# A change to a kernel

A Trainium2 kernel in raw Bass. Each change is traced through the code before it is run; then its result is given, and at the end why.

## The inputs

From the reference program:

~~~python
D_MODEL = 1024
BATCH = 1
SEQ = 256
DEPTH = 2
GRID_W = 64
CTX_LEN = 256
N_MIXERS = 2
N_A_LAYERS = (DEPTH + 1) // 2
N_B_LAYERS = DEPTH // 2
D_FF = 2816
N_MOD = 9
EPS = 1e-6
ROPE_BASE = 10000.0
Q_BLOCK = 128
NEG_INF = -1e30
A_HEADS = 8
A_HEAD_DIM = 64
A_V_DIM = 2 * A_HEAD_DIM
A_QKV_COLS = 3 * A_HEADS * A_V_DIM
A_WIDTH = A_HEADS * A_V_DIM
B_Q_HEADS = 16
B_KV_HEADS = 4
B_HEAD_DIM = 64
B_GROUP = B_Q_HEADS // B_KV_HEADS
B_QKV_COLS = (B_Q_HEADS + 2 * B_KV_HEADS) * B_HEAD_DIM
B_WIDTH = B_Q_HEADS * B_HEAD_DIM
WINDOW = 128
BAND_BLOCK = 128
HEAD_DIM = 64
NORM_EPS = 1e-6
RWKV_HEADS = 8
RWKV_WIDTH = RWKV_HEADS * HEAD_DIM
RWKV_DECAY_RANK = 64
RWKV_ICLR_RANK = 64
RWKV_GATE_RANK = 128
RWKV_GN_EPS = 64e-5
NSA_Q_HEADS = 8
NSA_KV_GROUPS = 2
NSA_CMP_LEN = 32
NSA_CMP_STRIDE = 16
NSA_CMP_HIDDEN = 256
NSA_SEL_BLOCK = 64
NSA_SEL_TOPN = 16
NSA_WINDOW = 512
NSA_FORCE_SCORE = 1e9
SWA_Q_HEADS = 8
SWA_KV_HEADS = 2
SWA_WINDOW = 128
REL_BUCKETS = 32
PEER_HEADS = 8
def setup_inputs(seed=0):
    out = dict(first_inputs(seed))
    for name, value in second_inputs(seed + 1).items():
        if name != "x":
            out[name + "_2"] = value
    return out
def setup_inputs(seed=0):
    import zlib
    import numpy as np
    out = dict(_drawn_inputs(seed))
    spreads = {}
    factors = {'b_q_gain': 6.371,
     'b_k_gain': 6.087,
     'b_sink': 8.0,
     'ln2_w_2': 3.203,
     'lnf_w_2': 2.844,
     'rwkv_k_k_2': 4.841,
     'rwkv_ln_w_2': 4.67,
     'rwkv_ln_b_2': 4.17,
     'nsa_pe_k_2': 7.796,
     'swa_sinks_2': 7.122}
    for name, (base, spread) in spreads.items():
        noise = np.random.default_rng([zlib.crc32(name.encode()), seed]).standard_normal(out[name].shape)
        drawn = base * np.exp(spread * noise) if base else spread * noise
        out[name] = __import__('jax').numpy.asarray(drawn.astype(out[name].dtype))
    for name, factor in factors.items():
        out[name] = (out[name] * factor).astype(out[name].dtype)
    return out
~~~

## The kernel

This version passes the check below. Parts that the changes do not touch are left out, as marked.

~~~python
import math
from contextlib import ExitStack
import numpy as np
import concourse.bass as bass
from concourse import mybir
P = 128
F32 = mybir.dt.float32
F32R = mybir.dt.float32r
U32 = mybir.dt.uint32
I32 = mybir.dt.int32
ALU = mybir.AluOpType
ACT = mybir.ActivationFunctionType
AX = mybir.AxisListType.X
D = 1024
DC = D // P
LAT, CTX = 256, 256
TOK = LAT + CTX
# ... lines 18 to 24 left out
A_HEADS = 8
LAM_INIT = 0.8 - 0.6 * math.exp(0.0)
# ... lines 27 to 30 left out
CH = 64
# ... lines 32 to 57 left out
    def add(name, layer, row, col, width=1):
# ... lines 59 to 164 left out
    at, out = 0, {}
# ... lines 166 to 174 left out
LEVELS = 6
# ... lines 176 to 190 left out
        at, w = CONST_AT[name]
# ... lines 192 to 241 left out
    def __init__(self, sem, unit=1):
        self.sem, self.unit, self.seen = sem, unit, {}
    def due(self, eng, n=1):
        self.seen[id(eng)] = self.seen.get(id(eng), 0) + n
        return self.unit * self.seen[id(eng)]
class Ring:
    def __init__(self, full, free, bufs):
        self.full, self.free, self.bufs = full, free, bufs
        self.claimed, self.taken = 0, 0
    def given_back(self, n=1):
        return max(self.claimed + n - len(self.bufs), 0)
    def filled(self, n=1):
        return self.taken + n
    def coming(self):
        return self.bufs[self.claimed % len(self.bufs)]
    def claim(self):
        self.claimed += 1
        return self.bufs[(self.claimed - 1) % len(self.bufs)]
    def take(self):
        self.taken += 1
        return self.bufs[(self.taken - 1) % len(self.bufs)]
def model_kernel(nc, wstream, adastream, adafirst, cond, cond_cols, vecs, consts, onehots, tokens, peer_uv, out):
    ctx = ExitStack()
    with ctx:
        def sem(name):
            return ctx.enter_context(nc.semaphore(name))
        def sb(name, shape, dt=F32):
            return ctx.enter_context(nc.sbuf_tensor(name, shape, dt))
# ... lines 270 to 282 left out
        small = sb("small", [P, 64])
        mini = sb("mini", [P, 784])
        with ExitStack() as split:
            def part(name, *shape):
                return split.enter_context(nc.sbuf_tensor(name, [P, *shape], F32R))
# ... lines 288 to 298 left out
        ps = ctx.enter_context(nc.psum_tensor("ps", [P, 8, 512], F32))
        def const(name, i=0, w=None):
            at, width = CONST_AT[name]
            w = w or width
            return cst[:, at + i * w:at + (i + 1) * w]
        def v(name, i=0, w=1):
            at = VEC_AT[name][0] + i
            return vec[:, at:at + w]
        ident, ones, bones = const("ident"), const("ones"), const("bones")
# ... lines 308 to 350 left out
        D_ = ring("psd", [ps[:, i, :] for i in range(4)])
        A_ = ring("psa", [ps[:, 4 + i, :] for i in range(4)])
# ... lines 353 to 357 left out
        class Stepper:
# ... lines 359 to 362 left out
            def mark(self, ins):
                self.n += 1
                ins.then_inc(self.chain, 1)
                return self.n
            def reached(self, n):
                self.eng.wait_ge(self.chain, n)
# ... lines 369 to 409 left out
            def mm(o, lhsT, rhs, start=True, stop=True, inc=None, **kw):
                ins = pe.matmul(o, lhsT, rhs, start=start, stop=stop, **kw)
                if inc is not None:
                    ins.then_inc(inc, 1)
                elif W.used and not start:
                    ins.then_inc(aside_used, 1)
                    W.used -= 1
                elif W.owed and not start:
                    ins.then_inc(w_free, 1)
                    W.owed -= 1
                return ins
            return mm
        def pe_project(pe, W, mm, name, l, cols, T, ring_of, src, parts_ready=False):
# ... lines 423 to 437 left out
        def act_part(act, k, T, sq=hT):
            act.wait_ge(res_ready.sem, res_ready.due(act))
            act.activation(sq[:, k, 0:T], xT[:, k, 0:T], ACT.Square).then_inc(part_ready.sem, 1)
        def dve_part(dve, step, k, T, sq=hT, total=None):
# ... lines 442 to 454 left out
        def pe_parts(pe, mm, T, idle=0):
# ... lines 456 to 470 left out
        def load_ln_exp(act):
            act.preload_act_table_set("natural_log_exp_and_others")
# ... lines 473 to 496 left out
        def dve_residual(dve, step, m, l, which, T, last, nxt=None):
# ... lines 498 to 506 left out
            for r in range(T // LAT):
                seg = xT[:, m, r * LAT:(r + 1) * LAT]
                ins = dve.scalar_tensor_tensor(out=seg, in0=bank[:, r * LAT:(r + 1) * LAT],
# ... lines 510 to 530 left out
        h_hi_ready = signal("h_hi_ready")
        raw_ready = signal("raw_ready")
        def groups_of(name, layer, cols, col=0):
            first = PLAN.index((name, layer, 0, col, 1))
# ... lines 535 to 587 left out
            def mm(self, o, pairs, start, stop, inc):
                for i, (a, b) in enumerate(pairs):
                    ins = self.pe.matmul(o, a, b, start=start and i == 0, stop=stop and i == len(pairs) - 1)
                if inc is not None:
                    ins.then_inc(inc, 1)
                elif self.owed and not start:
                    ins.then_inc(split_ring.free, 1)
                    self.owed -= 1
# ... lines 596 to 605 left out
        def pe_by_chunk(pe, SW, columns, T, key, before=lambda k: None, amid=lambda k: None, behind=lambda k: None):
# ... lines 607 to 628 left out
        def pe_split_project(pe, SW, name, cols, T, r, abreast=0, before=lambda k: None):
            if abreast:
                pe.wait_ge(r.free, r.given_back(abreast))
                pe_by_chunk(pe, SW, [(c, r, r.claim()) for c in cols[:abreast]], T, lambda k, c: (name, 0, k * P, c),
                            before)
            for c in cols[abreast:]:
                pe.wait_ge(r.free, r.given_back())
                bank = r.claim()
                for k in range(DC):
                    SW.mm(bank[:, 0:T], three(SW.next(name, 0, k * P, c), h_parts(k, 0, T)), k == 0, k == DC - 1,
                          r.full if k == DC - 1 else None)
# ... lines 640 to 726 left out
        def act_first_norm(act, step, groups, T):
# ... lines 728 to 732 left out
            def tokens(k):
                act.wait_ge(xn_ready.sem, xn_ready.due(act))
                act.wait_ge(mod_set, k + 1)
                step(modulate(act, 0, 0, T, k))
                act.activation(h_hi[:, k, 0:T], hT[:, k, 0:T], ACT.Copy).then_inc(h_hi_ready.sem, 1)
# ... lines 738 to 760 left out
        def dve_split_norm(dve, step, groups, l, sub, T, abreast=False):
            weights = SplitLo(dve, step, groups, BEGUN, BEGUN)
            dve.wait_ge(rstd_ready.sem, rstd_ready.due(dve))
            for k in range(DC + 2):
# ... lines 765 to 768 left out
                if k >= 2:
                    j = k - 2
                    dve.wait_ge(h_hi_ready.sem, h_hi_ready.due(dve))
                    for r in range(T // LAT):
                        seg = slice(r * LAT, (r + 1) * LAT)
                        ins = dve.scalar_tensor_tensor(out=h_lo[:, j, seg], in0=hT[:, j, seg],
# ... lines 775 to 786 left out
        def pe_ffn(pe, W, mm, which, l, T, idle=0, first=False):
            SW = SplitWeights(pe, W)
# ... lines 789 to 827 left out
        def act_ffn(act, step, which, l, sub, T, following, first=False):
# ... lines 829 to 862 left out
        def dve_ffn(dve, step, which, l, sub, T, following, ada=(), nxt=None, first=False):
# ... lines 864 to 896 left out
        oT = hT
# ... lines 898 to 903 left out
        O_ = Carve(SPLIT_END)
        sqo_ring = ring("sqo", [O_(TOK) for _ in range(2)])
        rso_ring = ring("rso", [O_(TOK) for _ in range(2)])
        def pe_sum(pe, mm, T):
            pe.wait_ge(sqh_ring.full, sqh_ring.filled())
            sq = sqh_ring.take()
            pe.wait_ge(A_.free, A_.given_back())
            mm(A_.claim()[:, 0:T], bones, sq[:, 0:T]).then_inc(A_.full, 1)
        def pe_rot(pe, mm):
# ... lines 913 to 915 left out
            mm(D_.claim()[:, 0:LAT], const("rot"), qn).then_inc(D_.full, 1)
        def act_squared(act, step, T):
# ... lines 918 to 921 left out
            raw, sq = raw_ring.claim(), sqh_ring.claim()
            act.activation(raw[:, 0:T], bank[:, 0:T], ACT.Copy).then_inc(raw_ring.full, 1)
# ... lines 924 to 959 left out
        def pe_a_qkv(pe, W, mm):
            SW = SplitWeights(pe, W)
# ... lines 962 to 980 left out
            banks = four_banks()
            values(1, range(1), banks)
            pe_sum(pe, mm, TOK)
            values(1, range(1, DC), banks)
# ... lines 985 to 987 left out
        def act_a_qkv(act, step):
# ... lines 989 to 995 left out
            act_root(act, step, TOK)
            weights.ahead()
            assert not weights.left
# ... lines 999 to 1005 stand in the diff
                    dve.wait_ge(D_.full, D_.filled())
                    bank = D_.take()
                    dve.tensor_copy(vA[:, t, half * 512:(half + 1) * 512], bank).then_inc(D_.free, 1)
# ... lines 1009 to 1038 left out
        A_UNITS = [(h, q) for q in range(4) for h in range(A_HEADS)]
        LAG = 3
# ... lines 1041 to 1055 left out
        SA, SB, SN = Attention("a"), Attention("b"), Attention("n")
        def keys_of(q):
            return (0, TOK) if q < QT else (LAT, TOK)
        def pe_a_attend(pe, W, mm):
            n = len(A_UNITS)
            for i in range(n + LAG + 1):
                if i < n:
                    h, q = A_UNITS[i]
                    k0, k1 = keys_of(q)
                    if i >= 2:
                        pe.wait_ge(SA.raised, i - 1)
                    s = a_banks[i % 2]
                    for c in range(2):
                        r = slice(c * HD, (c + 1) * HD)
                        mm(s[:, c, 0:k1 - k0], qT[r, h, q * P:(q + 1) * P], kT[r, h, k0:k1],
                           inc=SA.scored if c else None)
                if LAG <= i < n + LAG:
# ... lines 1073 to 1075 left out
                    pe.wait_ge(SA.even, u + 1)
                    for j in range((k1 - k0) // P):
                        ins = pe.transpose(t[:, j * P:(j + 1) * P], a[:, j * P:(j + 1) * P], ident)
                    ins.then_inc(SA.turned, 1)
                if i > LAG:
                    u = i - LAG - 1
                    h, q = A_UNITS[u]
                    k0, k1 = keys_of(q)
                    t, o = turned[u % 4], value_banks[u % 2]
                    pe.wait_ge(SA.kept, u + 1)
                    if u >= 2:
                        pe.wait_ge(SA.stored, u - 1)
                    nk = (k1 - k0) // P
# ... lines 1089 to 1110 stand in the diff
                    u = i - LAG
                    k0, k1 = keys_of(A_UNITS[u][1])
                    w = k1 - k0
                    act.wait_ge(SA.turned, u + 1)
                    act.activation(turned[u % 4][:, 0:w // P, :],
                                   turn_banks[u % 2][:, 0:w].rearrange("p (a b) -> p a b", b=P),
                                   ACT.Copy).then_inc(SA.kept, 1)
                if i < n:
                    k0, k1 = keys_of(A_UNITS[i][1])
                    w = k1 - k0
                    act.wait_ge(SA.peaked, i + 1)
                    for c in range(2):
# ... lines 1123 to 1132 stand in the diff
                if i < n:
                    k0, k1 = keys_of(A_UNITS[i][1])
                    dve.wait_ge(SA.scored, i + 1)
                    dve.tensor_reduce(nmax[:, i % 8, :], a_banks[i % 2][:, :, 0:k1 - k0], AX, ALU.max,
                                      negate=True).then_inc(SA.peaked, 1)
                if 1 <= i < n + 1:
                    u = i - 1
                    rs = rsum[:, u % 8, :]
                    dve.wait_ge(SA.raised, u + 1)
                    dve.reciprocal(rs, rs).then_inc(a_inverse, 1)
                if i >= LAG + 2:
                    x = i - LAG - 2
                    h, q = A_UNITS[x]
                    dve.wait_ge(SA.valued, x + 1)
                    dve.tensor_copy(oT[:, h, q * P:(q + 1) * P], value_banks[x % 2][:, 0:P]).then_inc(SA.stored, 1)
                if 2 <= i < n + 2:
                    u = i - 2
                    k0, k1 = keys_of(A_UNITS[u][1])
# ... lines 1151 to 1153 left out
                    dve.scalar_tensor_tensor(out=a[:, 0:w], in0=p[:, 0, 0:w], scalar=rs[:, 0:1], in1=p[:, 1, 0:w],
                                             op0=ALU.mult, op1=ALU.add).then_inc(SA.even, 1)
        a_inverse, a_scaled = sem("a_inverse"), sem("a_scaled")
        def pool_a_attend(pool):
            for u, (h, q) in enumerate(A_UNITS):
                k0, k1 = keys_of(q)
                p, rs = a_probs[u % 3][:, 1, 0:k1 - k0], rsum[:, u % 8, :]
                pool.wait_ge(a_inverse, u + 1)
# ... lines 1162 to 1174 stand in the diff
                    act_rsqrt(act, step, r, bank, 1.0 / P, eps)
# ... lines 1176 to 1187 stand in the diff
                if m:
                    act_part(act, m - 1, TOK)
            act_part(act, DC - 1, TOK)
# ... lines 1191 to 1196 stand in the diff
                    r = rso_ring.take()
                    step(dve.scalar_tensor_tensor(out=oT[:, h, :], in0=oT[:, h, :], scalar=small[:, 1:2], in1=r,
                                                  op0=ALU.mult, op1=ALU.mult))
                    dve.sem_inc(rso_ring.free, 1)
                    dve.sem_inc(raw_ready.sem, 1)
                if h >= 1:
                    dve.wait_ge(h_hi_ready.sem, h_hi_ready.due(dve))
                    dve.tensor_tensor(h_lo[:, h - 1, :], oT[:, h - 1, :], h_hi[:, h - 1, :].bitcast(F32),
# ... lines 1205 to 1228 left out
        def pe_b_qkv(pe, W, mm):
            SW = SplitWeights(pe, W)
# ... lines 1231 to 1255 left out
            banks = [D_.claim() for _ in range(4)]
# ... lines 1257 to 1348 left out
        def dve_b_attend(dve, step):
            step(dve.tensor_scalar(sink_neg, v("b_sink", 0, B_HEADS), -1.0, None, ALU.mult))
            n = len(B_PAIRS)
            for i in range(n + LAG + 2):
# ... lines 1353 to 1361 left out
                if i >= LAG + 2:
# ... lines 1363 to 1365 left out
                    dve.tensor_copy(oB[:, ux, qx * P:(qx + 1) * P], value_banks[x % 2][:, 0:P]).then_inc(SB.stored, 1)
# ... lines 1367 to 1419 left out
        def copy_out(dve, dst, w):
            dve.wait_ge(D_.full, D_.filled())
            bank = D_.take()
            dve.tensor_copy(dst, bank[:, 0:w]).then_inc(D_.free, 1)
        def slot(n, k=1):
            return arena[:, B0 + n * 1024:B0 + (n + k) * 1024]
        def fm(n):
            return slot(n).rearrange("p (m t) -> p m t", t=LAT)
# ... lines 1428 to 1432 left out
        rt, kt, at_, bt = pcum, pinv, pprev, iclr
        vtok, atok, btok, ktok = (slot(n).rearrange("p (t f) -> p t f", t=2) for n in (15, 11, 0, 1))
        utok = slot(7).rearrange("p (t f) -> p t f", t=2)
        xat = slot(4).rearrange("p (m t f) -> p m t f", m=4, t=2)
        lrb, lrk = (slot(n, 2).rearrange("p (t h f) -> p t h f", t=2, h=8) for n in (5, 13))
        by_chunk = [slot(16 + n // 4)[:, (n % 4) * 256:(n % 4 + 1) * 256].rearrange("p (u j) -> p u j", j=CH)
                    for n in range(24)]
        LT, LAK, X, XT, LTL, Y = ([by_chunk[4 * i:4 * i + 2], by_chunk[4 * i + 2:4 * i + 4]] for i in range(6))
# ... lines 1441 to 1448 stand in the diff
        mix_ready = signal("mix_ready")
        late_ready = signal("late_ready")
        level_ready, turned_ready = signal("level_ready"), signal("turned_ready")
        act_ready = signal("act_ready")
# ... lines 1453 to 1456 left out
        def pe_rwkv_in(pe, W, mm, l):
# ... lines 1458 to 1466 left out
            pe.wait_ge(act_ready.sem, act_ready.due(pe))
# ... lines 1468 to 1473 left out
            pe.wait_ge(mix_ready.sem, mix_ready.due(pe))
# ... lines 1475 to 1479 left out
            pe.wait_ge(mix_ready.sem, mix_ready.due(pe))
# ... lines 1481 to 1483 left out
        def act_rwkv_in(act, step, l):
# ... lines 1485 to 1487 left out
            act.sem_inc(act_ready.sem, 1)
            for m in range(RC):
                for dst, bias in ((ld, "w0"), (iclr, "a0")):
                    act.wait_ge(A_.full, A_.filled())
                    bank = A_.take()
                    act.activation(dst[:, m], bank[:, 0:LAT], ACT.Sigmoid, bias=v(bias, l * RC + m)).then_inc(A_.free, 1)
            for m in range(RC):
                act.wait_ge(A_.full, A_.filled())
                bank = A_.take()
                act.activation(gate[:, m], bank[:, 0:LAT], ACT.Copy).then_inc(A_.free, 1)
# ... lines 1498 to 1513 left out
        def dve_rwkv_in(dve, step, l):
# ... lines 1515 to 1535 left out
            dve.sem_inc(mix_ready.sem, 1)
# ... lines 1537 to 1555 left out
            dve.sem_inc(mix_ready.sem, 1)
# ... lines 1557 to 1560 left out
            step(dve.tensor_tensor(bt, iclr, pinv, ALU.mult))
            mix(10)
            step(dve.scalar_tensor_tensor(out=at_, in0=kk, scalar=-1.0, in1=pprev, op0=ALU.mult, op1=ALU.mult))
            step(dve.tensor_copy(p_end, pcum[:, :, CH - 1::CH]))
            mix(11)
            for m in range(RC):
# ... lines 1567 to 1573 stand in the diff
                for u in range(4):
                    for c in range(2):
# ... lines 1576 to 1581 stand in the diff
                bank = ring_of.claim()
                for u in range(4):
                    for c, r in enumerate(ROWS):
                        mm(bank[r, u * CH:(u + 1) * CH], a[r, u, :], b(u, c, r), inc=ring_of.full if u == 3 and c else None)
            def tokens(src):
                for t in range(2):
                    pe.wait_ge(A_.free, A_.given_back())
                    bank = A_.claim()
# ... lines 1590 to 1638 stand in the diff
                    for g in range(2):
                        f = slice((2 * u + g) * HD, (2 * u + g + 1) * HD)
                        for c, r in enumerate(ROWS):
                            mm(banks[c][ROWS[g], u * CH:(u + 1) * CH], atok[r, t, f], XT[t][g][r, u, :],
                               inc=A_.full if u == 3 and g else None)
            for t, g in CHAINS:
                pe.wait_ge(act_ready.sem, act_ready.due(pe))
                by_rows(A_, XT[t][g], lambda u, c, r: W1[t][g][r, u, :])
        def act_rwkv_core(act, step, l):
            def tokens(dst):
                for t in range(2):
                    act.wait_ge(A_.full, A_.filled())
                    bank = A_.take()
                    act.activation(dst[:, t], bank, ACT.Copy).then_inc(A_.free, 1)
            def rows_out(dst, ready=None):
                act.wait_ge(A_.full, A_.filled())
                bank = A_.take()
                ins = act.activation(dst, bank[:, 0:4 * CH].rearrange("p (u j) -> p u j", j=CH), ACT.Copy)
                if ready:
                    step(ins)
                    act.sem_inc(A_.free, 1)
# ... lines 1660 to 1674 stand in the diff
                for c in range(2):
                    act.wait_ge(A_.full, A_.filled())
                    bank = A_.take()
                    act.activation(xat[:, :, t, c * CH:(c + 1) * CH],
                                   bank[:, 0:4 * CH].rearrange("p (u j) -> p u j", j=CH), ACT.Copy).then_inc(A_.free, 1)
            for t, g in CHAINS:
                rows_out(by_group(utok, t)[:, :, g, :])
        def dve_rwkv_core(dve, step, l):
            def four(ap):
# ... lines 1684 to 1692 stand in the diff
                return dve.tensor_tensor(
                    dst.rearrange("p u (c j) -> p u c j", j=CH),
                    rows_of(D_.take()).unsqueeze(2).to_broadcast(wide),
                    const(mask).rearrange("p (c j) -> p c j", j=CH).unsqueeze(1).to_broadcast(wide), ALU.mult)
            def added(t, g):
                dve.wait_ge(D_.full, D_.filled())
# ... lines 1699 to 1733 stand in the diff
        gn_ring = ring("gn", [ps[:, 4], ps[:, 5]])
        N_ = ring("nsa_p", [ps[:, 6], ps[:, 7]])
        NSA_COLS = [*range(IN["nq"], IN["nvs"], P), IN["nkw"]]
# ... lines 1737 to 1739 left out
        def pe_rwkv_out(pe, W, mm, l):
# ... lines 1741 to 1750 left out
            for c in range(LAT // CH):
                t, r = c // 2, ROWS[c % 2]
                if c:
                    pe.wait_ge(mix_ready.sem, mix_ready.due(pe))
                    pe.wait_ge(D_.free, D_.given_back(2))
                    banks = [D_.claim() for _ in range(2)]
                    for u in range(4):
                        for g, q in enumerate(ROWS):
                            mm(banks[g][r, u * HD:(u + 1) * HD], xat[q, u, t, r], state[c - 1][q, u, :],
                               inc=D_.full if u == 3 else None)
                    project(CHAIN_STEPS)
                if c < LAT // CH - 1:
                    if c:
                        pe.wait_ge(mix_ready.sem, mix_ready.due(pe))
# ... lines 1765 to 1773 left out
            pe.wait_ge(mix_ready.sem, mix_ready.due(pe))
            banks = y_banks_of[l] = []
# ... lines 1776 to 1790 left out
            for m in range(RC):
                pe.wait_ge(mix_ready.sem, mix_ready.due(pe))
                mm(banks[m][:, LAT:2 * LAT], const("centre"), y_[:, m], inc=centred.sem)
            project(6)
            for m in range(RC):
                pe.wait_ge(act_ready.sem, act_ready.due(pe))
# ... lines 1797 to 1891 left out
        K_ = ring("nsa_k", [ps[:, 4 + i, :] for i in range(3)])
# ... lines 1893 to 1899 left out
        def pe_nsa_in(pe, W, mm, l):
# ... lines 1901 to 1910 left out
            def folded(n):
# ... lines 1912 to 1914 left out
                for h in range(2):
                    mm(bank[:, h * 30:(h + 1) * 30], hid_parts[:, n, h * P:(h + 1) * P], const("fold"),
                       inc=K_.full if h else None)
# ... lines 1918 to 1942 left out
            banks = [D_.claim() for _ in range(2)]
# ... lines 1944 to 1974 left out
        def dve_offsets(dve, step, l, n):
# ... lines 1976 to 1978 left out
            banks = [D_.take()[:, 0:LAT].rearrange("p (c l x) -> p c l x", l=8, x=2) for _ in range(2)]
            for par in range(2):
                r = slice(par * HD, (par + 1) * HD)
                for a in range(2):
                    pos = v(("pe_k", "pe_v")[n], l * 16 + a * 8, 8)[r, :]
                    for g in range(2):
                        o = zpe[r, n, a * 8:(a + 1) * 8, g, 0:N_CMP].rearrange("p l c -> p c l")
                        ins = dve.tensor_tensor(o, banks[g][r, a:a + N_CMP, :, par],
# ... lines 1987 to 2009 left out
        def pe_cmp_swa(pe, W, mm, l):
            pe.wait_ge(kcmp_ready.sem, kcmp_ready.due(pe))
            for q in range(QT):
                pe.wait_ge(D_.free, D_.given_back(2))
                banks = [D_.claim() for _ in range(2)]
# ... lines 2015 to 2028 left out
            banks = [D_.claim() for _ in range(2)]
# ... lines 2030 to 2050 left out
        def dve_cmp_swa(dve, step):
# ... lines 2052 to 2056 left out
            for q in range(QT):
                mask = const("cmp", q, N_CMP).unsqueeze(1).to_broadcast([P, 4, N_CMP])
# ... lines 2059 to 2099 left out
        def pe_rel(pe, W, mm, l):
# ... lines 2101 to 2117 left out
            for i in range(n + LAG + 1):
# ... lines 2119 to 2142 left out
                if i > LAG:
# ... lines 2144 to 2155 left out
                    blocks = blocks_of(kind, q)
# ... lines 2157 to 2259 left out
        def pe_merge(pe, W, mm, l):
            SW = SplitWeights(pe, W)
# ... lines 2262 to 2286 left out
            banks = [D_.claim() for _ in range(2)]
# ... lines 2288 to 2292 left out
            for m in range(2, DC):
                if m == DC - 1:
                    pe.wait_ge(A_.free, A_.given_back())
                    first = A_.claim()
# ... lines 2297 to 2309 left out
            second = D_.claim()
# ... lines 2311 to 2342 left out
            for x in range(2):
                mm(bank[:, x * P:(x + 1) * P], qc[:, x * P:(x + 1) * P], W.standing("peer_subkeys", l, 0, x * P),
                   inc=A_.full if x else None)
# ... lines 2346 to 2405 left out
        def dve_merge(dve, step, l):
            weights = SplitLo(dve, step, merge_groups(l), ahead=1)
            for n, (whole, hi, lo) in enumerate(TO_SPLIT):
                dve.wait_ge(h_hi_ready.sem, h_hi_ready.due(dve))
                ins = dve.tensor_tensor(lo, whole, hi.bitcast(F32), ALU.subtract)
# ... lines 2411 to 2417 left out
            for n in range(N_MERGE + 1):
# ... lines 2419 to 2426 left out
                if n < N_MERGE:
# ... lines 2428 to 2433 left out
                    dst = mtmp if i else merged[:, m]
# ... lines 2435 to 2485 left out
        E_.at = 12 * P * DC
# ... lines 2487 to 2600 left out
        def act_peer_query(act, step, w=LAT):
# ... lines 2602 to 2703 left out
        def dve_numbers(dve, step, t, h, first, n, width):
            some, sq = slice(first, first + n), [P, 2, n, width]
# ... lines 2706 to 2789 left out
                    dve_peer_out(dve, step, 0, base + SLOTS)
            dve_peer_out(dve, step, 1, base + N_SLOTS)
        block = ctx.enter_context(nc.Block())
# ... lines 2793 to 2799 stand in the diff
        def _(pe):
            W = Weights(pe)
            mm = make_mm(pe, W)
            def b_out():
                pe_bias(pe, mm)
                SW = SplitWeights(pe, W)
                pe.wait_ge(D_.free, D_.given_back())
                keep_on(pe, D_.coming(), 4)
                pe_split_project(pe, SW, "b_w_o", range(0, D, P), LAT, D_, 4)
# ... lines 2809 to 2835 left out
            for n, s in enumerate(stages):
# ... lines 2837 to 2839 left out
                if n not in RUN_ON:
                    end_phase(pe)
        @block.scalar
# ... lines 2843 to 2848 stand in the diff
                    if k in (1, 3, 5):
                        weights.ahead()
                def scaled(k):
                    if k != 1:
                        act.wait_ge(part_added.sem, part_added.due(act))
                    act.activation(hT[:, k, 0:LAT], xT[:, k, 0:LAT], ACT.Copy, scale=mod[:, 1, 7 * DC + k, 0:1])
# ... lines 2855 to 2861 left out
                act_part(act, DC - 1, LAT)
                scaled(DC - 2)
                act_parts(act, step, LAT)
# ... lines 2865 to 2871 stand in the diff
                lambda: act_b_qkv(act, step),
                lambda: act_b_attend(act),
                b_out,
# ... lines 2875 to 2893 left out
        def _(dve):
            step = Stepper(dve, dve_chain)
            def b_out():
                dve_bias(dve, step)
                weights = SplitLo(dve, step, with_next(groups_of("b_w_o", 0, D), ffn_groups("post", 1)), ahead=1)
                for k in range(DC):
                    dve.wait_ge(h_hi_ready.sem, h_hi_ready.due(dve))
# ... lines 2901 to 2966 left out
        def _(sp):
# ... lines 2968 to 2976 left out
            for n in range(W_TILES):
# ... lines 2978 to 2999 left out
                slot = NTH[n] % W_SLOTS
# ... lines 3001 to 3015 left out
def pack(inputs):
# ... lines 3017 to 3026 left out
        at, w = VEC_AT[name]
# ... lines 3028 to 3062 left out
    first = by_row[:, :, :2].transpose(3, 1, 0, 2, 4).reshape(DC, P, DC * 2 * P)
# ... lines 3064 to 3068 left out
    tokens = np.ascontiguousarray(tok.T.reshape(DC, P, TOK).transpose(1, 0, 2))
# ... lines 3070 to 3087 left out
~~~

## The check

Each version is built for the chip and then run in the instruction-level simulator with its race detector on. The run must end, and the outputs must be finite and agree with the reference within bounds. A version can fail by a data race, a semaphore race, a deadlock, NaN or inf, wrong values, a read of memory that it has not written, or a refusal by the build. The simulator fills memory that was never written with NaN and refuses most reads of bytes that still belong to an earlier tile.

## Change 1, to the kernel above

~~~diff
--- before.py
+++ after.py
@@ -999,7 +999,6 @@
         def dve_a_qkv(dve, step):
             dve.wait_ge(cst_loaded, 16)
             step(dve.tensor_scalar(a_gain, v("a_q_gain"), SCALE, None, ALU.mult))
-            step(dve.tensor_scalar(small[:, 1:2], v("a_subln"), 1.0 - LAM_INIT, None, ALU.mult))
             weights = dve_split_norm(dve, step, A_QKV, 0, 1, TOK)
             def values(half):
                 for t in range(4):
@@ -1089,22 +1088,7 @@
                     for j in range(nk):
                         mm(o[:, 0:P], vA[:, k0 // P + j, h * P:(h + 1) * P], t[:, j, :], j == 0, j == nk - 1,
                            SA.valued if j == nk - 1 else None)
-                if i >= n + LAG - 1:
-                    pe_head_sum(pe, mm, i - (n + LAG - 1))
-            pe.wait_ge(SA.stored, n)
-        def pe_head_sum(pe, mm, h):
-            if h < A_HEADS:
-                pe.wait_ge(A_.free, A_.given_back())
-                pe.wait_ge(sqo_ring.full, sqo_ring.filled())
-                bank = A_.claim()
-                assert h >= 2 or bank is A_.bufs[h]
-                mm(bank, ones, sqo_ring.take()).then_inc(A_.full, 1)
-        def act_head_square(act, step, h):
-            act.wait_ge(sqo_ring.free, sqo_ring.given_back())
-            sq = sqo_ring.claim()
-            step(act.activation(sq, oT[:, h, :], ACT.Square))
-            act.sem_inc(sqo_ring.full, 1)
-        def act_a_attend(act, step):
+        def act_a_attend(act):
             n = len(A_UNITS)
             for i in range(n + LAG):
                 if i >= LAG:
@@ -1123,10 +1107,6 @@
                         ins = act.activation(a_probs[i % 3][:, c, 0:w], a_banks[i % 2][:, c, 0:w], ACT.Exp,
                                              bias=nmax[:, i % 8, c:c + 1], accum_out=rsum[:, i % 8, c:c + 1])
                     ins.then_inc(SA.raised, 1)
-                if n <= i < n + 2:
-                    h = i - n
-                    act.wait_ge(SA.stored, A_UNITS.index((h, 3)) + 1)
-                    act_head_square(act, step, h)
         def dve_a_attend(dve, step):
             n = len(A_UNITS)
             for i in range(n + LAG + 2):
@@ -1162,13 +1142,26 @@
                 pool.tensor_scalar(p, p, rs[:, 1:2], small[:, 0:1], ALU.mult, ALU.mult).then_inc(a_scaled, 1)
         def pe_a_out(pe, W, mm):
             SW = SplitWeights(pe, W)
-            pe_split_project(pe, SW, "a_w_o", range(0, D, P), TOK, D_, 4, lambda k: pe_head_sum(pe, mm, k + 2))
+            def head_sum(h):
+                if h < A_HEADS:
+                    pe.wait_ge(A_.free, A_.given_back())
+                    pe.wait_ge(sqo_ring.full, sqo_ring.filled())
+                    mm(A_.claim(), ones, sqo_ring.take()).then_inc(A_.full, 1)
+            head_sum(0)
+            head_sum(1)
+            pe_split_project(pe, SW, "a_w_o", range(0, D, P), TOK, D_, 4, lambda k: head_sum(k + 2))
             SW.close()
             pe_parts(pe, mm, TOK, 4)
         def act_a_out(act, step):
+            load_ln_exp(act)
             weights = SplitHi(act, with_next(groups_of("a_w_o", 0, D), ffn_groups("post", 0)), ahead=1)
-            for h in range(A_HEADS + 1):
+            for h in range(A_HEADS + 2):
                 if h < A_HEADS:
+                    act.wait_ge(sqo_ring.free, sqo_ring.given_back())
+                    sq = sqo_ring.claim()
+                    step(act.activation(sq, oT[:, h, :], ACT.Square))
+                    act.sem_inc(sqo_ring.full, 1)
+                if 1 <= h < A_HEADS + 1:
                     act.wait_ge(A_.full, A_.filled())
                     act.wait_ge(rso_ring.free, rso_ring.given_back())
                     bank, r = A_.take(), rso_ring.claim()
@@ -1176,12 +1169,10 @@
                     act.sem_inc(sqo_ring.free, 1)
                     act.sem_inc(A_.free, 1)
                     act.sem_inc(rso_ring.full, 1)
-                if h + 2 < A_HEADS:
-                    act_head_square(act, step, h + 2)
-                if h >= 1:
+                if h >= 2:
                     act.wait_ge(raw_ready.sem, raw_ready.due(act))
-                    act.activation(h_hi[:, h - 1, :], oT[:, h - 1, :], ACT.Copy).then_inc(h_hi_ready.sem, 1)
-                if h in (1, 3, 5):
+                    act.activation(h_hi[:, h - 2, :], oT[:, h - 2, :], ACT.Copy).then_inc(h_hi_ready.sem, 1)
+                if h in (2, 4, 6):
                     weights.ahead()
             for m in range(DC):
                 weights.ahead()
@@ -1191,6 +1182,7 @@
             act_parts(act, step, TOK)
         def dve_a_out(dve, step):
             weights = SplitLo(dve, step, with_next(groups_of("a_w_o", 0, D), ffn_groups("post", 0)), ahead=1)
+            step(dve.tensor_scalar(small[:, 1:2], v("a_subln"), 1.0 - LAM_INIT, None, ALU.mult))
             for h in range(A_HEADS + 1):
                 if h < A_HEADS:
                     dve.wait_ge(rso_ring.full, rso_ring.filled())
@@ -1441,8 +1433,10 @@
         W1 = LTL
         ROWS = [slice(i * CH, (i + 1) * CH) for i in range(2)]
         CHAINS = [(t, g) for t in range(2) for g in range(2)]
-        LATER_AT = {(1, 0): [("ka", 0)], (1, 2): [("ka", 1)], (2, 0): [("br", 0)], (3, 0): [("br", 1)],
-                    (4, 0): [("kr", 0)], (5, 0): [("kr", 1)]}
+        LATER_AT = {1: [("ka", 0), ("ka", 1)], 2: [("br", 0)], 3: [("br", 1)], 4: [("kr", 0)], 5: [("kr", 1)]}
+        def pair(blocks, t):
+            n = {id(LT): 0, id(LAK): 1, id(X): 2, id(XT): 3, id(LTL): 4, id(Y): 5}[id(blocks)]
+            return slot(16 + n)[:, t * 512:(t + 1) * 512]
         state = [mini[:, c * 256:(c + 1) * 256].rearrange("p (m i) -> p m i", i=HD) for c in range(3)]
         p_end = mini[:, 768:784].rearrange("p (m c) -> p m c", c=4)
         y_ = at_
@@ -1567,7 +1561,9 @@
                 dve.wait_ge(D_.full, D_.filled())
                 bank = D_.take()
                 dve.tensor_tensor(bonus[:, m], bank[:, 0:LAT], zv[:, m], ALU.mult).then_inc(D_.free, 1)
+        odd_at = {}
         def pe_rwkv_core(pe, W, mm, l):
+            odd_at[l] = A_.claimed % 2
             def gram(a, b, t):
                 pe.wait_ge(D_.free, D_.given_back(2))
                 banks = [D_.claim() for _ in range(2)]
@@ -1576,6 +1572,16 @@
                         x = slice(t * P + c * CH, t * P + (c + 1) * CH)
                         for g, r in enumerate(ROWS):
                             mm(banks[g][ROWS[c], u * CH:(u + 1) * CH], a[r, u, x], b[r, u, x],
+                               inc=D_.full if u == 3 and c else None)
+            def gram_turned(a, b, t):
+                pe.wait_ge(D_.free, D_.given_back(2))
+                banks = [D_.claim() for _ in range(2)]
+                for u in range(4):
+                    for c in range(2):
+                        x = slice(t * P + c * CH, t * P + (c + 1) * CH)
+                        at = (u // 2 * 2 + c) * CH
+                        for g, r in enumerate(ROWS):
+                            mm(banks[g][ROWS[u % 2], at:at + CH], a[r, u, x], b[r, u, x],
                                inc=D_.full if u == 3 and c else None)
             def by_rows(ring_of, a, b):
                 pe.wait_ge(ring_of.free, ring_of.given_back())
@@ -1590,49 +1596,62 @@
                     for m in range(RC):
                         ins = pe.transpose(bank[:, m * P:(m + 1) * P], src[:, m, t * P:(t + 1) * P], ident)
                     ins.then_inc(A_.full, 1)
-            def turn(t, g):
-                by_rows(A_, XT[t][g], lambda u, c, r: ident[r, c * CH:(c + 1) * CH])
+            def turn(t):
+                pe.wait_ge(A_.free, A_.given_back())
+                bank = A_.claim()
+                for g in range(2):
+                    for p in range(2):
+                        ins = pe.transpose(bank[:, (2 * g + p) * P:(2 * g + p + 1) * P],
+                                           XT[t][g][:, 2 * p:2 * p + 2].rearrange("p u j -> p (u j)"), ident)
+                ins.then_inc(A_.full, 1)
+            def first(t):
+                pe.wait_ge(A_.free, A_.given_back(2))
+                banks = [A_.claim() for _ in range(2)]
+                assert banks[0] is A_.bufs[0] or banks[0] is A_.bufs[2]
+                for g in range(2):
+                    pe.wait_ge(level_ready.sem, level_ready.due(pe))
+                    for p in range(2):
+                        for s, q in enumerate(ROWS):
+                            for c, r in enumerate(ROWS):
+                                mm(banks[s][r, (2 * g + p) * CH:(2 * g + p + 1) * CH], LTL[t][g][q, 2 * p + c, :],
+                                   X[t][g][q, 2 * p + c, :], inc=A_.full if g and p and c else None)
+            if odd_at[l]:
+                pe.wait_ge(A_.free, A_.given_back())
+                A_.claim()
+                pe.sem_inc(A_.full, 1)
             grams = dict(ka=(kt, at_), br=(bt, rt), kr=(kt, rt))
             for t in range(2):
                 gram(bt, at_, t)
+                gram_turned(bt, at_, t)
             for src in (zv, at_, bt):
                 tokens(src)
-            for c in CHAINS:
-                pe.wait_ge(mix_ready.sem, mix_ready.due(pe))
-                turn(*c)
+            for t in range(2):
+                pe.wait_ge(mix_ready.sem, mix_ready.due(pe, 2))
+                turn(t)
             for level in range(1, LEVELS):
-                for i, (t, g) in enumerate(CHAINS):
-                    pe.wait_ge(level_ready.sem, level_ready.due(pe))
+                for t in range(2):
                     pe.wait_ge(turned_ready.sem, turned_ready.due(pe))
-                    by_rows(A_, LTL[t][g], lambda u, c, r: X[t][g][r, u, :])
-                    for name, of in LATER_AT.get((level, i), ()):
-                        if (name, of) in (("ka", 0), ("br", 0)):
-                            pe.wait_ge(late_ready.sem, late_ready.due(pe))
-                        if (name, of) == ("ka", 0):
-                            tokens(kt)
-                        gram(*grams[name], of)
+                    first(t)
                 added = {}
-                def second(t, g):
+                for t in range(2):
                     pe.wait_ge(act_ready.sem, act_ready.due(pe))
-                    by_rows(D_, Y[t][g], lambda u, c, r: XT[t][g][r, u, :])
-                    added[t, g] = D_.claimed
-                def turn_added(t, g):
-                    pe.wait_ge(D_.free, added[t, g])
-                    turn(t, g)
+                    for g in range(2):
+                        by_rows(D_, Y[t][g], lambda u, c, r: XT[t][g][r, u, :])
+                        added[t] = D_.claimed
+                for name, of in LATER_AT[level]:
+                    if (name, of) in (("ka", 0), ("br", 0)):
+                        pe.wait_ge(late_ready.sem, late_ready.due(pe))
+                    if (name, of) == ("ka", 0):
+                        tokens(kt)
+                    gram(*grams[name], of)
                 if level < LEVELS - 1:
-                    for c in CHAINS[:3]:
-                        second(*c)
-                    turn_added(*CHAINS[0])
-                    second(*CHAINS[3])
-                    for c in CHAINS[1:]:
-                        turn_added(*c)
-                else:
-                    for c in CHAINS:
-                        second(*c)
+                    for t in range(2):
+                        pe.wait_ge(D_.free, added[t])
+                        turn(t)
             for t, g in CHAINS:
                 by_rows(A_, LAK[t][g], lambda u, c, r: vtok[r, t, (2 * u + g) * HD:(2 * u + g + 1) * HD])
             for t in range(2):
-                pe.wait_ge(D_.free, added[t, 1])
+                pe.wait_ge(D_.free, added[t])
                 pe.wait_ge(A_.free, A_.given_back(2))
                 banks = [A_.claim() for _ in range(2)]
                 for u in range(4):
@@ -1660,15 +1679,29 @@
                     act.sem_inc(ready.sem, 1)
                 else:
                     ins.then_inc(A_.free, 1)
+            if odd_at[l]:
+                act.wait_ge(A_.full, A_.filled())
+                A_.take()
+                act.sem_inc(A_.free, 1)
             for dst in (vtok, atok, btok):
                 tokens(dst)
             for level in range(1, LEVELS):
-                for t, g in CHAINS:
-                    rows_out(X[t][g], turned_ready)
-                for i, (t, g) in enumerate(CHAINS):
-                    rows_out(Y[t][g], act_ready)
-                    if ("ka", 0) in LATER_AT.get((level, i), ()):
-                        tokens(ktok)
+                for t in range(2):
+                    act.wait_ge(A_.full, A_.filled())
+                    bank = A_.take()
+                    step(act.activation(pair(X, t), bank, ACT.Copy))
+                    act.sem_inc(A_.free, 1)
+                    act.sem_inc(turned_ready.sem, 1)
+                for t in range(2):
+                    act.wait_ge(A_.full, A_.filled(2))
+                    at = 4 + A_.bufs.index(A_.take())
+                    A_.take()
+                    step(act.activation(pair(Y, t).rearrange("p (a s j) -> p a s j", s=2, j=CH),
+                                        ps[:, at:at + 2, 0:4 * CH].rearrange("p s (a j) -> p a s j", j=CH), ACT.Copy))
+                    act.sem_inc(A_.free, 2)
+                    act.sem_inc(act_ready.sem, 1)
+                if level == 1:
+                    tokens(ktok)
             for t, g in CHAINS:
                 rows_out(W1[t][g], act_ready)
             for t in range(2):
@@ -1684,9 +1717,11 @@
                 return ap.unsqueeze(1).to_broadcast([P, 4, CH])
             def rows_of(bank):
                 return bank[:, 0:4 * CH].rearrange("p (u j) -> p u j", j=CH)
+            def masked_by(dst, mask):
+                dve.wait_ge(D_.full, D_.filled())
+                return dve.tensor_tensor(dst, rows_of(D_.take()), four(mask), ALU.mult)
             def masked(dst, mask):
-                dve.wait_ge(D_.full, D_.filled())
-                return dve.tensor_tensor(dst, rows_of(D_.take()), four(const(mask)), ALU.mult)
+                return masked_by(dst, const(mask))
             def masked_wide(dst, mask):
                 dve.wait_ge(D_.full, D_.filled())
                 wide = [P, 4, 2, CH]
@@ -1699,35 +1734,33 @@
                 dve.tensor_tensor(XT[t][g], XT[t][g], rows_of(D_.take()), ALU.add).then_inc(D_.free, 1)
             def level_of(t, g, level):
                 return dve.tensor_tensor(LTL[t][g], LT[t][g], four(const("level", level, CH)), ALU.mult)
-            for pair in (CHAINS[:2], CHAINS[2:]):
-                marks = [step.mark(masked(LT[t][g], "before")) for t, g in pair]
-                for i, (t, g) in enumerate(pair):
+            for two in (CHAINS[:2], CHAINS[2:]):
+                marks = [step.mark(masked_by(XT[t][g], const("level", 0, CH))) for t, g in two]
+                for i, (t, g) in enumerate(two):
                     step.reached(marks[i])
                     dve.sem_inc(D_.free, 1)
-                    marks[i] = step.mark(level_of(t, g, 0))
-                for i, (t, g) in enumerate(pair):
-                    step.reached(marks[i])
-                    marks[i] = step.mark(dve.tensor_tensor(XT[t][g], LTL[t][g], four(const("same")), ALU.add))
-                for i, (t, g) in enumerate(pair):
+                    marks[i] = step.mark(dve.tensor_tensor(XT[t][g], XT[t][g], four(const("same")), ALU.add))
+                for i, (t, g) in enumerate(two):
                     step.reached(marks[i])
                     dve.sem_inc(mix_ready.sem, 1)
+                    marks[i] = step.mark(masked(LT[t][g], "before"))
+                for i, (t, g) in enumerate(two):
+                    step.reached(marks[i])
+                    dve.sem_inc(D_.free, 1)
                     level_of(t, g, 1).then_inc(level_ready.sem, 1)
             dve.tensor_tensor(kt, kmod, pinv, ALU.mult).then_inc(late_ready.sem, 1)
             for level in range(1, LEVELS):
-                for i in range(len(CHAINS)):
-                    for name, t in LATER_AT.get((level, i), ()):
-                        for g in range(2):
-                            if name == "ka":
-                                ins = masked(LAK[t][g], "before")
-                            else:
-                                ins = masked_wide((lrb if name == "br" else lrk)[:, t, g::2], "upto")
-                            ins.then_inc(D_.free, 1)
-                for i, (t, g) in enumerate(CHAINS):
+                for t, g in CHAINS:
                     added(t, g)
-                    if level < LEVELS - 1 and i == 1:
-                        level_of(*CHAINS[0], level + 1).then_inc(level_ready.sem, 1)
+                for name, t in LATER_AT[level]:
+                    for g in range(2):
+                        if name == "ka":
+                            ins = masked(LAK[t][g], "before")
+                        else:
+                            ins = masked_wide((lrb if name == "br" else lrk)[:, t, g::2], "upto")
+                        ins.then_inc(D_.free, 1)
                 if level < LEVELS - 1:
-                    for t, g in CHAINS[1:]:
+                    for t, g in CHAINS:
                         level_of(t, g, level + 1).then_inc(level_ready.sem, 1)
                 if level == 1:
                     dve.tensor_tensor(rt, zr, pcum, ALU.mult).then_inc(late_ready.sem, 1)
@@ -2793,7 +2826,7 @@
         GATHER_STAGE = 17
         SPLIT_STAGES = (1, 3, 4, 5, 6, 8, 9, 16, 24)
         N_STAGES = 10 + 2 * 8 + 1
-        RUN_ON = (0, 2, 3, 4, 16, 24, 12, 13, 20, 21)
+        RUN_ON = (0, 3, 4, 16, 24, 12, 13, 20, 21)
         phases_before = [sum(n not in RUN_ON for n in range(m)) for m in range(N_STAGES)]
         out_done = signal("out_done", 16)
         @block.tensor
@@ -2843,6 +2876,7 @@
         def _(act):
             step = Stepper(act, act_chain)
             def b_out():
+                load_ln_exp(act)
                 weights = SplitHi(act, with_next(groups_of("b_w_o", 0, D), ffn_groups("post", 1)), ahead=1)
                 for k in range(DC):
                     act.activation(h_hi[:, k, 0:LAT], oB[:, k, :], ACT.Copy).then_inc(h_hi_ready.sem, 1)
@@ -2865,7 +2899,7 @@
             stages = [
                 lambda: act_ffn(act, step, "pre", 0, 0, TOK, A_QKV, True),
                 lambda: (act_a_qkv(act, step), act_lambda(act, step)),
-                lambda: act_a_attend(act, step),
+                lambda: act_a_attend(act),
                 lambda: act_a_out(act, step),
                 lambda: act_ffn(act, step, "post", 0, 2, TOK, ffn_groups("pre", 1)),
                 lambda: act_ffn(act, step, "pre", 1, 0, TOK, B_QKV),
~~~

### Trace

1. Hunks in order.
 - dve_a_qkv: the write of `small[:, 1:2]` is removed.
 - pe_a_attend, act_a_attend: the head sums, two early squares and `pe.wait_ge(SA.stored, n)` are removed.
 - pe_a_out, act_a_out: head sums 0 and 1, all squares, and a root/`h_hi` skew of one more trip. Touches sqo, rso, `A_`, `raw_ready`.
 - dve_a_out: gains the `small[:, 1:2]` write.
 - `LATER_AT` keyed by level; new `pair()` on slots 16 to 21.
 - pe_rwkv_core: `odd_at`, `gram_turned`, `turn(t)`, `first(t)`, counts of `mix_ready`, `level_ready`, `turned_ready`, `act_ready`.
 - act_rwkv_core: whole-pair copies of X and Y.
 - dve_rwkv_core: XT masked straight from PSUM, new order.
 - `RUN_ON` loses 2; `load_ln_exp` in b_out; the stage list call loses `step`.

2. Does any reader of oT in stage 3 outrun stage 2? The two early squares formerly waited on `SA.stored`. The wait is gone, but with 2 out of `RUN_ON` the line `if n not in RUN_ON: end_phase(pe)` now closes stage 2. The body of `end_phase` is left out; it is the same boundary that separates, for example, stage 1 (qT, kT, vA written) from stage 2. The PSUM banks of attention (`a_banks`, `turn_banks`, `value_banks`) are separated from `A_`/`D_` by it too, so the dropped assert on `A_.bufs[h]` is not needed.

3. `small[:, 1:2]`: its printed reader is `scalar=small[:, 1:2]` in dve_a_out, on the same engine. The Trainium skill's VectorE page warns that a [P,1] result used as the next operation's scalar is stale without a semaphore. The write is inside `step(...)`, whose class has `mark` and `reached`, a chain wait. It closes.

4. Head loop, first trips. PE: `head_sum(0)` waits sqo.full 1 and `head_sum(1)` waits 2. ACT: h=0 square 0; h=1 square 1 (two slots, no give-back owed), then root 0 after `A_.full`, freeing sqo and filling rso. h=2: square 2 needs one sqo free, given by root 0; then root 1; then `h_hi` 0 after `raw_ready`. DVE's h=0 multiply needs only rso 1 and supplies `raw_ready`.
 PE's `before(0)` is `head_sum(2)`, needing square 2, issued ahead of `h_hi` 0. In the middle, `before(3)` needs square 5, made in ACT's trip h=5 before `h_hi` 3. Last: h=8 does root 7 and `h_hi` 6; h=9 does `h_hi` 7. Eight squares, eight sums, eight roots.

5. Could `weights.ahead()` block ACT before a square that PE needs? At h=2 it follows square 2 and `h_hi` 0, so PE can pass k=0. The old call at h=1 also followed `h_hi` 0. Calls at h=4 and 6 follow `h_hi` 2 and 4 with squares 4 and 6 already issued. No cycle.

6. RWKV: which gram feeds which buffer? PE issues `gram(bt, at_, t)`, then `gram_turned(bt, at_, t)`. DVE takes `D_` in that order: `masked_by(XT...)` for g=0,1 first, then `masked(LT...)`. So XT receives the plain gram, rows = chunk c, block = u. LT receives the turned one, rows = u%2, block = 2*(u//2)+c. Is this crossed with the later products?

7. `turn(t)` transposes XT blocks 2p, 2p+1 as one 128x128. Row s*64+i, column c'*64+j goes to row c'*64+j, column s*64+i. XT row half s is chunk s and block 2p+c' is unit 2p+c', so X has row half = unit parity, block 2p+chunk. That is LT's and LTL's turned form.
 `first(t)` multiplies `LTL[q, 2p+c]` by `X[q, 2p+c]`: unit 2p+s, chunk c, into `banks[s][ROWS[c], 2g+p]`. ACT's view `p (a s j)` places it at Y row half c, block 2p+s: the plain form. `by_rows(D_, Y, XT)` pairs plain with plain and adds into plain XT. The final uses with `atok` and W1 also need plain XT. The layouts agree.

8. `pair`: `by_chunk[4*i + 2*t + g]` lies in slot 16+i at t*512+g*256, four blocks of 64. `pair` gives t*512 to t*512+512, so g then u then j. `turn` writes columns (2g+p)*128, matching; Y's a = 2g+p, each 128 wide, matching.

9. PSUM row tiles. The PSUM page says different row tiles of one tiling mode writing one bank × quadrant collide. In `first`, bank s receives only operands at q = ROWS[s], one row tile. In `gram_turned`, bank g receives only row tile g. Closed by the indices.

10. Adjacent banks for Y: `ps[:, at:at+2, 0:256]` needs the first claim on index 0 or 2. With `odd_at` one bank is burned by PE and released by ACT. After that: tokens 6, turn 2, first 2+2, tokens(kt) 2, turn 2 per level: always even. The assert holds. PE code is built before ACT's, so `odd_at[l]` exists when ACT reads it.
 `first` raises `A_.full` at g=p=c=1 for s=0 and s=1, twice; ACT waits `filled(2)` and frees 2.

11. Can `pe.sem_inc(A_.full, 1)` overtake an unfinished matmul's increment? The PSUM page says a sequencer increment is no completion signal. Any earlier `A_` products belong to the preceding stage. The stage list is left out; N_STAGES gives eight per layer and 10, 11, 18, 19 are not in `RUN_ON`, so if in, core, out stand first, a phase end precedes the core. Later transposes are dispatched after the increment. ACT's `sem_inc` follows its wait. It closes given that order.

12. Counts. mix_ready: DVE 4, PE 2 waits of 2. turned_ready: ACT 1 per t, PE 1 per t. act_ready: 1 per t, then 4 for W1 as PE waits. level_ready: 4 before the loop, 4 at the end of levels 1 to 4, so 20; `first` waits 2 per t over 5 levels, 20.
 `D_` order at level 1: four seconds, then ka 0, ka 1 (two banks each); DVE does four `added`, then four masked LAK. At level 2: four, then br 0. ACT: X, X, Y, Y, then `tokens(ktok)`, matching PE's `first`, `first`, `tokens(kt)`.
 late_ready: kt precedes the loop; rt comes at the end of level 1 and is awaited at level 2. No cycle appears.

13. Overwrites. LTL for the next level is written after all four `added`, whose `D_.full` follows every `first` in PE order; the TensorE page says matmuls complete in program order. X is rewritten after a turn that PE issued after `first`. Y is rewritten after the next `first`, behind the seconds. `turn(t)` waits `D_.free, added[t]`, with DVE freeing in order. In setup, XT's in-place add and LT before `level_of` sit behind `step.reached`.

14. Values: XT is now gram × level 0 rather than gram × before × level 0. This is equal if the level 0 mask lies inside "before". The constants are left out; a level mask of a block-triangular inverse has that form, but no printed line proves it.

15. Operands: the Y copy is ACT reading PSUM and writing SBUF, [P,4,2,64], partition in dim 0. Transposes are fp32, 128x128, into 128 columns of one bank. `load_ln_exp` only selects a table set before Ln/Exp use.

16. Weighing: no printed line shows a fault. The riskiest new access is ACT's two-bank read into `pair(Y, t)`, closed by `A_.filled(2)` and the parity assert. The remaining doubts are the level 0 mask (wrong values) and the early `sem_inc` (semaphore race). The forecast is a pass.

Verdict before the run: it passes the check (chance of passing: 82 in 100).

### Result

The version passed the check. It also gave the right result on a Trainium2 chip.

## Why change 1 passed

A near version was refused by the build:

~~~text
AssertionError: 
  line 2860, in _: s()
  line 2850, in <lambda>: lambda l=l: pe_rwkv_core(pe, W, mm, l),
  line 1628, in pe_rwkv_core: first(t)
  line 1608, in first: assert banks[0] is A_.bufs[0] or banks[0] is A_.bufs[2]
~~~

From that version to this one:

~~~diff
--- before.py
+++ after.py
@@ -1562,5 +1562,7 @@
                 bank = D_.take()
                 dve.tensor_tensor(bonus[:, m], bank[:, 0:LAT], zv[:, m], ALU.mult).then_inc(D_.free, 1)
+        odd_at = {}
         def pe_rwkv_core(pe, W, mm, l):
+            odd_at[l] = A_.claimed % 2
             def gram(a, b, t):
                 pe.wait_ge(D_.free, D_.given_back(2))
@@ -1614,4 +1616,8 @@
                                 mm(banks[s][r, (2 * g + p) * CH:(2 * g + p + 1) * CH], LTL[t][g][q, 2 * p + c, :],
                                    X[t][g][q, 2 * p + c, :], inc=A_.full if g and p and c else None)
+            if odd_at[l]:
+                pe.wait_ge(A_.free, A_.given_back())
+                A_.claim()
+                pe.sem_inc(A_.full, 1)
             grams = dict(ka=(kt, at_), br=(bt, rt), kr=(kt, rt))
             for t in range(2):
@@ -1674,4 +1680,8 @@
                 else:
                     ins.then_inc(A_.free, 1)
+            if odd_at[l]:
+                act.wait_ge(A_.full, A_.filled())
+                A_.take()
+                act.sem_inc(A_.free, 1)
             for dst in (vtok, atok, btok):
                 tokens(dst)
~~~

The weak place is the copy of `Y`. ACT reads both products of `first` with one access, `ps[:, at:at + 2, 0:4 * CH]`, where `at = 4 + A_.bufs.index(A_.take())`. `A_` has four banks, `ps[:, 4]` to `ps[:, 7]`, so the two claims must be adjacent banks, and the assertion holds them to 4, 5 or 6, 7. Banks 5, 6 are adjacent too, but `first(1)` starts two banks after `first(0)`, so on an odd count one of the two pairs starts at index 3: bank 7 with bank 4, while the slice would run past the eight banks.

The claim counter carries over from earlier stages, whose full code is not printed. The near version reached `first(t)` with an odd count, and the build refused it at `assert banks[0] is A_.bufs[0] or banks[0] is A_.bufs[2]`. The message does not say which layer.

This version differs only by `odd_at[l] = A_.claimed % 2` and the spare claim: PE claims one bank and raises `A_.full`, ACT takes it and raises `A_.free`. Both sides stay in step. Later claims before and between the `first` calls are even: 6 for `tokens`, 2 for `turn`, then per level 4 in `first`, 2 turns in four levels, 2 more for `kt` at level 1. Every pair therefore starts at index 0 or 2. The deciding rule comes from the code and its assertion.

The trace in hindsight. Step 10 decided it: it named the burned bank, recounted the even claims and showed that `odd_at[l]` is set before ACT's code reads it; the near run confirms that an odd count does occur.

Steps 2, 5, 11, 14 and 15 rested in part on left-out lines: `end_phase`, the split-weight class, the stage list, the mask constants and the table use. The pass settles step 14's doubt for these inputs: masking with level 0 alone gives right values. It also settles, in the simulator, step 11's doubt about the early `sem_inc`; the chip run shows only that its result was right.

To carry over. When a change reads two ring banks as one adjacent slice, check the parity of the ring's counter on entry, carried over from earlier stages, and count every claim between pairs; any spare claim needs its matching take and release on the consumer.
